# One encoder layer with Fourier mixing and a gated convolutional feed-forward block

A Trainium2 kernel in Tile, and a series of changes to it. Each change is traced through the code, then its result is given.

The kernel normalises the embeddings, mixes tokens with a real DFT over folded even and odd row pairs, adds the scaled residual, normalises again, and runs a gated feed-forward block with a three-tap convolution and a last normalisation. Most products split both operands into a high and a low `F32R` part, and `mm3` accumulates three matmuls per step in PSUM; the up-projection builds each of its 22 trips from seven block products. TensorE fills `bank` tiles in eight PSUM slots, ScalarE and VectorE empty them, GpSimd does elementwise work in SBUF, and DMAs move weights and the DRAM tiles `h1d` and `gd`. Large SBUF tiles share 46 `t4` slots, with seven `t2` and 24 `small` slots beside them. Tracked reads and writes of each tile, DRAM tiles included, order the engines, and a slot is released after the last access of its tile.

## The inputs

The reference program's inputs, by name, type and shape:

~~~text
x: float32 [1, 1024, 1024]
emb_ln_g: float32 [1024]
emb_ln_b: float32 [1024]
fn_w_in: float32 [1, 1024, 1024]
fn_b_in: float32 [1, 1024]
fn_w_out: float32 [1, 1024, 1024]
fn_b_out: float32 [1, 1024]
ssd_w_in: float32 [0, 1024, 6208]
ssd_conv_w: float32 [0, 5, 4096]
ssd_conv_b: float32 [0, 4096]
ssd_a_log_fwd: float32 [0, 32]
ssd_a_log_bwd: float32 [0, 32]
ssd_dt_bias_fwd: float32 [0, 32]
ssd_dt_bias_bwd: float32 [0, 32]
ssd_d: float32 [0, 32]
ssd_norm_g: float32 [0, 2048]
ssd_w_out: float32 [0, 2048, 1024]
ln_tok_g: float32 [1, 1024]
ln_tok_b: float32 [1, 1024]
ff_w_up: float32 [1, 1024, 5632]
ff_conv_w: float32 [1, 3, 5632]
ff_conv_b: float32 [1, 5632]
ff_w_down: float32 [1, 2816, 1024]
ln_ffn_g: float32 [1, 1024]
ln_ffn_b: float32 [1, 1024]
~~~

## The kernel

This version passes the check below.

~~~python
import math
from contextlib import ExitStack
import numpy as np
import concourse.bass as bass
import concourse.tile as tile
from concourse import mybir
from concourse._compat import with_exitstack
F32 = mybir.dt.float32
F32R = mybir.dt.float32r
AF = mybir.ActivationFunctionType
ALU = mybir.AluOpType
P = 128
SEQ = 1024
D = 1024
KT = D // P
G = 8
GD = 128
DFF = 2816
NF = DFF // P
HALF = 512
NFREQ = 514
EPS = 1e-5
ALPHA = 2.0 ** 0.25
def parts(v):
    w = np.ascontiguousarray(v, np.float64).astype(np.float32)
    u = w.view(np.uint32).astype(np.uint64)
    u = (u + 0x7FF + ((u >> 12) & 1)) & 0xFFFFF000
    hi = u.astype(np.uint32).view(np.float32)
    return hi, (np.asarray(v, np.float64) - hi).astype(np.float32)
def constants():
    j = np.arange(1, 64)
    d = np.arange(GD)
    s = 1.0 / math.sqrt(GD)
    ang = 2.0 * np.pi * ((d[:, None] * j[None, :]) % GD) / GD
    ctab = np.concatenate(
        [np.cos(ang), np.ones((GD, 1)), np.where(d % 2 == 0, 1.0, -1.0)[:, None], np.sin(ang)], axis=1
    ) * s
    n = np.arange(HALF)
    k = np.arange(HALF + 1)
    a2 = 2.0 * np.pi * ((n[:, None] * k[None, :]) % SEQ) / SEQ
    cc = np.zeros((HALF, NFREQ))
    cc[:, : HALF + 1] = np.cos(a2) / 32.0
    ss = np.sin(a2[:, :HALF]) / 32.0
    ss[:, 0] = 0.0
    ss[0] = 0.0
    alt = np.zeros((P, NFREQ))
    alt[0, : HALF + 1] = np.where(k % 2 == 0, -1.0, 1.0) / 32.0
    for r in (32, 64, 96):
        alt[r] = alt[0]
    dlt = np.zeros((40, 2))
    dlt[:8, 0] = 32.0
    dlt[32:40, 0] = 32.0
    msk = np.zeros((8, 520))
    for g in range(8):
        msk[g, 2 * g : 2 * g + 2] = 1.0
        msk[g, 16 + 63 * g : 16 + 63 * (g + 1)] = 1.0
    m0 = np.ones((P, 1))
    m0[0] = 0.0
    small = np.concatenate([ctab, np.eye(P), m0, np.full((P, 2), -0.5)], axis=1)
    f = np.float32
    return {
        "c_small": small.astype(f),
        "c_cos": np.stack([v.reshape(4, P, NFREQ) for v in parts(cc)], axis=2),
        "c_sin": np.stack([v.reshape(4, P, HALF) for v in parts(ss)], axis=2),
        "c_alt": alt.astype(f),
        "c_dlt": dlt.astype(f),
        "c_msk": msk.astype(f),
    }
def row_order():
    t = np.arange(HALF)
    r = (SEQ - t) % SEQ
    r[0] = HALF
    return np.concatenate([t, r])
def layout(inp):
    a = {}
    a["x"] = inp["x"][0][row_order()].reshape(8, P, D)
    a["winT"] = inp["fn_w_in"][0].T.reshape(G, GD, D)
    wo = inp["fn_w_out"][0].reshape(G, GD, D)
    a["w1"] = wo[:, 1:64].reshape(4, 126, D)
    a["w2"] = wo[:, :64:-1].reshape(4, 126, D)
    e = wo[:, 0:65:64].reshape(16, D)
    we = np.zeros((80, D), e.dtype)
    for r in (0, 32, 64):
        we[r : r + 16] = e
    a["we"] = we
    up = inp["ff_w_up"][0].reshape(2, KT // 2, P, 2, NF, P)
    a["wup"] = up.transpose(4, 3, 2, 0, 1, 5).reshape(NF, 2, P, D)
    a["wd"] = inp["ff_w_down"][0].reshape(NF, P, D)
    cw = np.concatenate([inp["ff_conv_w"][0], inp["ff_conv_b"][0][None]], axis=0).reshape(4, 2, NF, P)
    a["cols"] = np.concatenate(
        [
            inp["emb_ln_g"].reshape(KT, P).T,
            inp["fn_b_in"][0].reshape(G, P).T,
            inp["ln_tok_g"][0].reshape(KT, P).T,
            inp["ln_tok_b"][0].reshape(KT, P).T,
            cw.transpose(3, 2, 1, 0).reshape(P, NF * 8),
        ],
        axis=1,
    )
    a["rows"] = np.stack(
        [
            inp["emb_ln_g"],
            inp["emb_ln_b"],
            inp["fn_b_out"][0],
            inp["ln_tok_g"][0],
            inp["ln_tok_b"][0],
            inp["ln_ffn_g"][0],
            inp["ln_ffn_b"][0],
        ]
    ).reshape(7, 1, D)
    a.update(constants())
    return {k: np.ascontiguousarray(v) for k, v in a.items()}
@with_exitstack
def encoder_layer(ctx: ExitStack, tc: tile.TileContext, a, out: bass.AP):
    nc = tc.nc
    cpool = ctx.enter_context(tc.tile_pool(name="cpool", bufs=1))
    pool = ctx.enter_context(tc.tile_pool(name="pool", bufs=1))
    ps = ctx.enter_context(tc.tile_pool(name="ps", bufs=8, space=bass.MemoryType.PSUM))
    dram = ctx.enter_context(tc.tile_pool(name="dram", bufs=1, space=bass.MemoryType.DRAM))
    N4, N2 = 46, 7
    def t4(shape, dt, name):
        return pool.tile(shape, dt, name=name, tag="t4", bufs=N4)
    def t2(shape, dt, name):
        return pool.tile(shape, dt, name=name, tag="t2", bufs=N2)
    def st(shape, dt, name):
        return pool.tile(shape, dt, name=name, tag="small", bufs=24)
    def bank(name):
        return ps.tile([P, 512], F32, name=name, tag="bank")
    def raw(ap):
        return ap.bitcast(F32)
    def flat(ap):
        return ap.rearrange("p a b -> p (a b)")
    def lows(lo, src, hi, eng=nc.vector):
        eng.tensor_tensor(out=lo, in0=src, in1=raw(hi), op=ALU.subtract)
    def split(hi, lo, src, eng=nc.vector):
        nc.scalar.copy(out=hi, in_=src)
        lows(lo, src, hi, eng)
    def mm3(outs, lh, ll, rh, rl, first, last, **kw):
        n = len(outs)
        for i in range(n):
            nc.tensor.matmul(outs[i], ll, rh[i], start=first, stop=False, **kw)
        for i in range(n):
            nc.tensor.matmul(outs[i], lh, rl[i], start=False, stop=False, **kw)
        for i in range(n):
            nc.tensor.matmul(outs[i], lh, rh[i], start=False, stop=last, **kw)
    hs = (slice(0, 512), slice(512, 1024))
    small = cpool.tile([P, 2 * P + 3], F32, name="small")
    nc.sync.dma_start(out=small, in_=a["c_small"])
    dft = small[:, 0:P]
    ident = small[:, P : 2 * P]
    m0 = small[:, 2 * P : 2 * P + 1]
    mhalf = small[:, 2 * P + 1 : 2 * P + 3]
    cols = cpool.tile([P, 32 + NF * 8], F32, name="cols")
    nc.sync.dma_start(out=cols, in_=a["cols"])
    def row(i, name):
        t = t4([P, D], F32, name)
        nc.sync.dma_start(out=t, in_=a["rows"][i].broadcast_to([P, D]))
        return t
    def stats(x, name, out):
        bs = st([P, 2, 6], F32, name + "bs")
        for h in range(2):
            nc.vector.bn_stats(out=bs[:, h], in_=x[:, hs[h]])
        nc.vector.bn_aggr(out=out, in_=bs)
    def rstd(mv, name):
        n = mv.shape[1]
        v = st([P, n], F32, name + "v")
        rs = st([P, n], F32, name + "rs")
        nc.vector.tensor_scalar(out=v, in0=mv[:, :, 1], scalar1=EPS, scalar2=None, op0=ALU.add)
        nc.gpsimd.tensor_tensor(out=rs, in0=v, in1=mhalf[:, 0:n], op=ALU.pow)
        return rs
    def center(x, mv, rs, q):
        nc.vector.tensor_scalar(
            out=x, in0=x, scalar1=mv[:, q, 0:1], scalar2=rs[:, q : q + 1], op0=ALU.subtract, op1=ALU.mult
        )
    xt = [None] * 8
    def load_x(i):
        xt[i] = t4([P, D], F32, f"x{i}")
        nc.sync.dma_start(out=xt[i], in_=a["x"][i])
    winT = []
    def load_win(g):
        t = t4([P, D], F32, f"winT{g}")
        nc.sync.dma_start(out=t, in_=a["winT"][g])
        winT.append(t)
    for g in range(4):
        load_win(g)
    load_x(0)
    load_x(4)
    for g in range(4, 8):
        load_win(g)
    load_x(1)
    load_x(5)
    embb = row(1, "embb")
    for i in range(2, 4):
        load_x(i)
        load_x(4 + i)
    eo = [None] * 4
    hT = [None] * 4
    gT = [None] * 4
    mvs = [None] * 8
    def pair_stats(t):
        mv = st([P, 2, 2], F32, f"mv{t}")
        for q in range(2):
            stats(xt[t + 4 * q], f"x{t}{q}", mv[:, q])
        mvs[t] = mv, rstd(mv, f"x{t}")
    def pair_center(t):
        f, r = xt[t], xt[4 + t]
        center(f, *mvs[t], 0)
        center(r, *mvs[t], 1)
        e = t4([P, D], F32, f"e{t}")
        o = t4([P, D], F32, f"o{t}")
        if t == 0:
            nc.vector.scalar_tensor_tensor(out=e, in0=r, scalar=m0, in1=f, op0=ALU.mult, op1=ALU.add)
            nc.vector.scalar_tensor_tensor(out=o, in0=f, scalar=m0, in1=r, op0=ALU.mult, op1=ALU.subtract)
        else:
            nc.vector.tensor_tensor(out=e, in0=f, in1=r, op=ALU.add)
            nc.gpsimd.tensor_tensor(out=o, in0=f, in1=r, op=ALU.subtract)
        eo[t] = (e, o)
        hT[t] = [[t4([P, KT, P], F32R, f"hT{t}{z}{l}") for l in range(2)] for z in range(2)]
    def turn(t, z):
        for q in range(2):
            b = bank(f"tr{t}{z}{q}")
            for i in range(4):
                c0 = (q * 4 + i) * P
                nc.tensor.transpose(out=b[:, i * P : (i + 1) * P], in_=eo[t][z][:, c0 : c0 + P], identity=ident)
            k = slice(4 * q, 4 * q + 4)
            split(flat(hT[t][z][0][:, k]), flat(hT[t][z][1][:, k]), b)
    def residual(t):
        for i in (t, 4 + t):
            nc.vector.tensor_tensor(out=xt[i], in0=xt[i], in1=embg, op=ALU.mult)
            nc.gpsimd.tensor_tensor(out=xt[i], in0=xt[i], in1=bout, op=ALU.add)
    wph = [t4([P, D], F32R, f"wph{kt}") for kt in range(KT)]
    wpl = [t4([P, D], F32R, f"wpl{kt}") for kt in range(KT)]
    wps = {}
    def project(kt, g):
        if g % 4 == 0:
            wps[kt] = bank(f"wps{g}{kt}")
        q = g % 4
        nc.tensor.matmul(
            wps[kt][:, q * P : (q + 1) * P], winT[g][:, kt * P : (kt + 1) * P], dft, start=True, stop=True
        )
    def project_done(kt, half, via_pool):
        b, c, sc = wps[kt], hs[half], cols[:, kt : kt + 1]
        nc.scalar.activation(out=wph[kt][:, c], in_=b, func=AF.Identity, scale=sc)
        if via_pool:
            v = t2([P, 512], F32, f"wpv{kt}")
            nc.scalar.activation(out=v, in_=b, func=AF.Identity, scale=sc)
            nc.gpsimd.tensor_tensor(out=wpl[kt][:, c], in0=v, in1=raw(wph[kt][:, c]), op=ALU.subtract)
        else:
            nc.vector.scalar_tensor_tensor(
                out=wpl[kt][:, c], in0=b, scalar=sc, in1=raw(wph[kt][:, c]), op0=ALU.mult, op1=ALU.subtract
            )
    def groups_of(w):
        return w.rearrange("p (g c) -> p g c", c=P)
    def spread(dst, src, q):
        m = slice(16 + 252 * q, 16 + 252 * (q + 1))
        e = slice(8 * q, 8 * q + 8)
        return (
            (dst[:, m].rearrange("p (g c) -> p g c", c=63), src[:, :, 0:63]),
            (dst[:, e].rearrange("p (g c) -> p g c", c=2), src[:, :, 63:65]),
        )
    def even_part(b):
        return b[:, 0:264].rearrange("p (g c) -> p g c", c=66)
    def mix_even(t):
        g = [t4([P, 2, 520], F32R, f"ge{t}"), t4([P, 2, 504], F32R, f"go{t}")]
        gT[t] = g
        be = [bank(f"be{t}{q}") for q in range(2)]
        he, hl = hT[t][0]
        for kt in range(KT):
            mm3(
                [even_part(x) for x in be],
                he[:, kt],
                hl[:, kt],
                [groups_of(wph[kt])[:, 4 * q : 4 * q + 4, 0:66] for q in range(2)],
                [groups_of(wpl[kt])[:, 4 * q : 4 * q + 4, 0:66] for q in range(2)],
                kt == 0,
                kt == KT - 1,
            )
        def done():
            for q in range(2):
                src = even_part(be[q])
                for hi, sr in spread(g[0][:, 0], src, q):
                    nc.scalar.copy(out=hi, in_=sr)
                for (hi, sr), (lo, _) in zip(spread(g[0][:, 0], src, q), spread(g[0][:, 1], src, q)):
                    lows(lo, sr, hi)
        return done
    def mix_odd(t):
        g = gT[t][1]
        bo = bank(f"bo{t}")
        ho, hl = hT[t][1]
        b3 = bo.rearrange("p (g c) -> p g c", c=64)
        for kt in range(KT):
            mm3(
                [b3],
                ho[:, kt],
                hl[:, kt],
                [groups_of(wph[kt])[:, :, 64:128]],
                [groups_of(wpl[kt])[:, :, 64:128]],
                kt == 0,
                kt == KT - 1,
            )
        def done():
            g3 = [g[:, l].rearrange("p (g c) -> p g c", c=63) for l in range(2)]
            split(g3[0], g3[1], b3[:, :, 1:64])
        return done
    hx = t2([P, KT, 65], F32R, "hx")
    ex = t2([P, 520], F32R, "ex")
    nc.gpsimd.memset(raw(hx), 0.0)
    nc.gpsimd.memset(raw(ex), 0.0)
    def mid_row():
        bx = [bank(f"bx{q}") for q in range(2)]
        for kt in range(KT):
            for l, w in enumerate((wph[kt], wpl[kt])):
                for q in range(2):
                    nc.tensor.matmul(
                        even_part(bx[q])[0:65],
                        hx[:, kt],
                        groups_of(w)[:, 4 * q : 4 * q + 4, 0:66],
                        start=kt == 0 and l == 0,
                        stop=kt == KT - 1 and l == 1,
                    )
        return bx
    def mid_done(bx):
        for r0 in (0, 64):
            for q in range(2):
                src = even_part(bx[q])[r0 : r0 + 1]
                for (hi, sr), (lo, _) in zip(
                    spread(ex[r0 : r0 + 1], src, q), spread(ex[r0 + 32 : r0 + 33], src, q)
                ):
                    split(hi, lo, sr)
    bT = cpool.tile([P, G], F32, name="bT")
    def bias_mul(g):
        nc.gpsimd.tensor_tensor(out=winT[g], in0=winT[g], in1=embb, op=ALU.mult)
    def bias_sum(g):
        nc.scalar.activation(out=winT[g], in_=winT[g], func=AF.Identity, accum_out=bT[:, g : g + 1])
    b8 = t2([40, 520], F32R, "b8")
    def bias_block():
        nc.vector.tensor_tensor(out=bT, in0=bT, in1=cols[:, 8:16], op=ALU.add)
        bb = bank("bb")
        nc.tensor.matmul(bb[:8, :P], bT, dft, start=True, stop=True)
        bs8 = t2([8, P], F32, "bs8")
        nc.scalar.copy(out=bs8, in_=bb[:8, :P])
        msk = t2([8, 520], F32, "msk")
        nc.sync.dma_start(out=msk, in_=a["c_msk"])
        nc.gpsimd.memset(raw(b8), 0.0)
        b8f = t2([8, 520], F32, "b8f")
        for w0, cw, s0 in ((0, 2, 63), (16, 63, 0)):
            m = slice(w0, w0 + 8 * cw)
            nc.vector.tensor_tensor(
                out=b8f[:, m].rearrange("p (g c) -> p g c", c=cw),
                in0=msk[:, m].rearrange("p (g c) -> p g c", c=cw),
                in1=bs8[:, s0 : s0 + cw].unsqueeze(1).broadcast_to([8, 8, cw]),
                op=ALU.mult,
            )
        nc.scalar.copy(out=b8[0:8], in_=b8f)
        lows(b8[32:40], b8f, b8[0:8])
    def table(name, src, n):
        tiles = []
        for t in range(4):
            tt = t4([P, 2, n], F32R, f"{name}{t}")
            nc.gpsimd.dma_start(out=tt, in_=src[t])
            tiles.append(tt)
        return tiles
    for g in range(4):
        for kt in range(KT):
            project(kt, g)
    pair_stats(0)
    for kt in range(KT):
        project_done(kt, 0, kt > 2)
    pair_center(0)
    for g in range(4, 7):
        for kt in range(4):
            project(kt, g)
    pair_stats(1)
    turn(0, 0)
    for kt in range(4):
        project(kt, 7)
    for kt in range(4):
        project_done(kt, 1, False)
    turn(0, 1)
    for kt in range(4, 8):
        for g in range(4, 8):
            project(kt, g)
        project_done(kt, 1, False)
    for g in range(2):
        bias_mul(g)
    pair_center(1)
    for l in range(2):
        nc.scalar.copy(out=hx[:, :, 64 * l : 64 * l + 1], in_=raw(hT[0][1][l][:, :, 0:1]))
    for t in range(4):
        de = mix_even(t)
        if t < 2:
            pair_stats(t + 2)
            for g in range(4 * t + 2, min(4 * t + 6, 8)):
                bias_mul(g)
        if t < 3:
            turn(t + 1, 0)
        de()
        if t < 2:
            pair_center(t + 2)
        do = mix_odd(t)
        if t < 3:
            turn(t + 1, 1)
        do()
        if t < 2:
            for g in range(4 * t, 4 * t + 4):
                bias_sum(g)
        if t == 0:
            embg = row(0, "embg")
            bout = row(2, "bout")
        if t == 1:
            alt = t2([P, NFREQ], F32R, "alt")
            nc.gpsimd.dma_start(out=alt, in_=a["c_alt"])
            dlt = cpool.tile([40, 2], F32R, name="dlt")
            nc.gpsimd.dma_start(out=dlt, in_=a["c_dlt"])
            ctab = table("ct", a["c_cos"], NFREQ)
            nc.scalar.mul(embg, embg, ALPHA)
            nc.vector.scalar_tensor_tensor(out=bout, in0=embb, scalar=ALPHA, in1=bout, op0=ALU.mult, op1=ALU.add)
        if t == 2:
            bx0 = mid_row()
            bias_block()
            mid_done(bx0)
            pte = t2([80, NFREQ], F32R, "pte")
            nc.gpsimd.memset(raw(pte), 0.0)
        if t in (1, 2):
            residual(t - 1)
    wee_f = t4([80, D], F32, "wee_f")
    nc.sync.dma_start(out=wee_f, in_=a["we"])
    wee = t4([80, D], F32R, "wee")
    folds, we, wo = [], [], []
    def fold_load(j):
        ta = t4([126, D], F32, f"w1_{j}")
        tb = t4([126, D], F32, f"w2_{j}")
        nc.sync.dma_start(out=ta, in_=a["w1"][j])
        nc.sync.dma_start(out=tb, in_=a["w2"][j])
        folds.append((ta, tb, t4([126, D], F32, f"wd_{j}")))
    def fold_sums(j):
        ta, tb, td = folds[j]
        nc.vector.tensor_tensor(out=td, in0=ta, in1=tb, op=ALU.subtract)
        nc.gpsimd.tensor_tensor(out=ta, in0=ta, in1=tb, op=ALU.add)
    def fold_split(j, lst, src):
        w = [t4([126, D], F32R, f"wf{len(we)}{len(wo)}{l}") for l in range(2)]
        split(w[0], w[1], src)
        lst.append(w)
    blocks = [slice(0, 128)] + [slice(16 + 126 * j, 142 + 126 * j) for j in range(4)]
    cs = (slice(0, 258), slice(258, 514))
    pt, qt = [], []
    def dft_cos(bi):
        sl = blocks[bi]
        m = sl.stop - sl.start
        bp = [bank(f"bp{bi}{q}") for q in range(2)]
        o2 = [bp[0][:m, 0:258], bp[1][:m, 0:256]]
        for t in range(4):
            ge = gT[t][0]
            mm3(
                o2,
                ge[:, 0, sl],
                ge[:, 1, sl],
                [ctab[t][:, 0, c] for c in cs],
                [ctab[t][:, 1, c] for c in cs],
                t == 0,
                False,
            )
        nc.tensor.matmul(bp[0][:m, 0:2], b8[:, sl], dlt, start=False, stop=False)
        for q in range(2):
            nc.tensor.matmul(o2[q], ex[:, sl], alt[:, cs[q]], start=False, stop=True)
        if bi == 0:
            w = pte
            for q in range(2):
                s16 = o2[q][0:16]
                nc.scalar.copy(out=w[0:16, cs[q]], in_=s16)
                lows(w[32:48, cs[q]], s16, w[0:16, cs[q]])
                nc.scalar.copy(out=w[64:80, cs[q]], in_=s16)
        else:
            w = t4([126, 2, NFREQ], F32R, f"pt{bi}")
            for q in range(2):
                split(w[:, 0, cs[q]], w[:, 1, cs[q]], o2[q])
        pt.append(w)
    def dft_sin(j):
        sl = slice(126 * j, 126 * (j + 1))
        bq = bank(f"bq{j}")
        for t in range(4):
            g = gT[t][1]
            mm3([bq[:126]], g[:, 0, sl], g[:, 1, sl], [stab[t][:, 0]], [stab[t][:, 1]], t == 0, t == 3)
        w = t4([126, 2, HALF], F32R, f"qt{j}")
        split(w[:, 0], w[:, 1], bq[:126])
        qt.append(w)
    for j in range(4):
        fold_load(j)
    stab = table("sn", a["c_sin"], HALF)
    for bi in range(5):
        dft_cos(bi)
        if bi == 0:
            nc.scalar.copy(out=wee, in_=wee_f)
        if bi < 4:
            fold_sums(bi)
        if bi:
            fold_split(bi - 1, wo, folds[bi - 1][2])
        if bi == 1:
            nc.vector.tensor_tensor(out=wee[64:80], in0=wee_f[64:80], in1=raw(wee[64:80]), op=ALU.subtract)
    q5 = t2([126, 5, 65], F32R, "q5")
    nc.gpsimd.memset(raw(q5), 0.0)
    for j in range(4):
        for l in range(2):
            nc.scalar.copy(out=q5[:, j, 64 * l : 64 * l + 1], in_=raw(pt[j + 1][:, l, HALF : HALF + 1]))
    nc.scalar.copy(out=q5[0:80, 4, 0:1], in_=raw(pt[0][:, HALF : HALF + 1]))
    for j in range(4):
        dft_sin(j)
        fold_split(j, we, folds[j][0])
        if j < 2:
            residual(j + 2)
    h1d = dram.tile([8, P, D], F32, name="h1d")
    vt = [[[t4([P, 2, 512], F32, f"v{q}{k2}{s}") for s in range(2)] for k2 in range(2)] for q in range(2)]
    def mid_out():
        b5 = [bank(f"b5{h}") for h in range(2)]
        for j in range(4):
            for l in range(2):
                for h in range(2):
                    nc.tensor.matmul(b5[h][0:65], q5[:, j], we[j][l][:, hs[h]], start=j == 0 and l == 0, stop=False)
        for h in range(2):
            nc.tensor.matmul(b5[h][0:65], q5[0:80, 4], wee[:, hs[h]], start=False, stop=True)
            z = xt[4][0:1, hs[h]]
            for r0 in (0, 64):
                nc.vector.tensor_tensor(out=z, in0=b5[h][r0 : r0 + 1], in1=z, op=ALU.add)
    def out_sin(t):
        kc = slice(t * P, (t + 1) * P)
        bv = [bank(f"bv{t}{h}") for h in range(2)]
        for j in range(4):
            mm3(
                bv,
                qt[j][:, 0, kc],
                qt[j][:, 1, kc],
                [wo[j][0][:, c] for c in hs],
                [wo[j][1][:, c] for c in hs],
                j == 0,
                j == 3,
            )
        for h in range(2):
            q = t2([P, 512], F32, f"q{t}{h}")
            nc.scalar.copy(out=q, in_=bv[h])
            f, r = xt[t][:, hs[h]], xt[4 + t][:, hs[h]]
            nc.gpsimd.tensor_tensor(out=f, in0=f, in1=q, op=ALU.subtract)
            nc.gpsimd.tensor_tensor(out=r, in0=r, in1=q, op=ALU.add)
    bws = {}
    def out_cos(t, part):
        kc = slice(t * P, (t + 1) * P)
        if part == 0:
            bws[t] = [bank(f"bw{t}{h}") for h in range(2)]
            for h in range(2):
                nc.tensor.matmul(bws[t][h], pt[0][:, kc], wee[:, hs[h]], start=True, stop=False)
        for j in (0, 1) if part == 0 else (2, 3):
            mm3(
                bws[t],
                pt[j + 1][:, 0, kc],
                pt[j + 1][:, 1, kc],
                [we[j][0][:, c] for c in hs],
                [we[j][1][:, c] for c in hs],
                False,
                j == 3,
            )
    def out_ln(t):
        mv = [st([P, 1, 2], F32, f"zmv{t}{q}") for q in range(2)]
        ids = (t, 4 + t)
        def adds(q):
            for h in range(2):
                z = xt[ids[q]][:, hs[h]]
                if ids[q] == 4:
                    nc.vector.scalar_tensor_tensor(out=z, in0=bws[t][h], scalar=m0, in1=z, op0=ALU.mult, op1=ALU.add)
                else:
                    nc.vector.tensor_tensor(out=z, in0=z, in1=bws[t][h], op=ALU.add)
        def finish(q, rs):
            center(xt[ids[q]], mv[q], rs, 0)
            nc.sync.dma_start(out=h1d[ids[q]], in_=xt[ids[q]])
        adds(0)
        stats(xt[ids[0]], f"z{t}0", mv[0][:, 0])
        rs0 = rstd(mv[0], f"z{t}0")
        adds(1)
        finish(0, rs0)
        stats(xt[ids[1]], f"z{t}1", mv[1][:, 0])
        finish(1, rstd(mv[1], f"z{t}1"))
    def out_turn(t, s, both=False):
        c = slice(t * P, (t + 1) * P)
        for q in range(2):
            b = bank(f"tt{t}{s}{q}")
            for u in range(4):
                c0 = (q * 4 + u) * P
                nc.tensor.transpose(
                    out=b[:, u * P : (u + 1) * P], in_=xt[4 * s + t][:, c0 : c0 + P], identity=ident
                )
            for u in range(4):
                k = 4 * q + u
                dst = vt[q][u // 2][s][:, u % 2, c]
                src = b[:, u * P : (u + 1) * P]
                g, be = cols[:, 16 + k : 17 + k], cols[:, 24 + k : 25 + k]
                if both and q == 1:
                    nc.vector.tensor_scalar(out=dst, in0=src, scalar1=g, scalar2=be, op0=ALU.mult, op1=ALU.add)
                else:
                    nc.scalar.activation(out=dst, in_=src, func=AF.Identity, scale=g, bias=be)
    raws, sums, ast, bst = {}, {}, {}, {}
    def load_up(j):
        raws[j] = []
        for v in range(2):
            w = t4([P, D], F32, f"wr{j}{v}")
            nc.sync.dma_start(out=w, in_=a["wup"][j, v])
            raws[j].append(w)
    def sub(o, x, y):
        nc.gpsimd.tensor_tensor(out=o, in0=x, in1=y, op=ALU.subtract)
    def prep_sums(j):
        w1, w2 = raws[j]
        s1, s2, s3, s4 = [t2([P, 512], F32, f"s{i}_{j}") for i in range(4)]
        nc.gpsimd.tensor_tensor(out=s1, in0=w2[:, 0:512], in1=w2[:, 512:], op=ALU.add)
        sub(s2, s1, w1[:, 0:512])
        sub(s3, w1[:, 0:512], w2[:, 0:512])
        sub(s4, w1[:, 512:], s2)
        sums[j] = {
            1: w1[:, 0:512],
            2: w1[:, 512:],
            3: s4,
            4: w2[:, 512:],
            5: s1,
            6: s2,
            7: s3,
        }
    def prep(j, which):
        for i in which:
            t = t4([P, 2, 4, P], F32R, f"a{i}_{j}")
            split(flat(t[:, 0]), flat(t[:, 1]), sums[j][i])
            ast[j, i] = t
    v11, v12 = [[vt[0][k2][s] for k2 in range(2)] for s in range(2)]
    v21, v22 = [[vt[1][k2][s] for k2 in range(2)] for s in range(2)]
    ca, cb = slice(0, 256), slice(256, 512)
    full = slice(0, 512)
    s1v, s2v, s4v = [], [], []
    bsrc = {1: v11, 2: v21, 3: v22, 4: s4v, 5: s1v, 6: s2v, 7: v12}
    def prep_b(i, c, eng=nc.vector):
        if i not in bst:
            bst[i] = [[t4([P, 2, 512], F32R, f"b{i}{k2}{l}") for l in range(2)] for k2 in range(2)]
        for k2 in range(2):
            hi, lo = bst[i][k2]
            split(hi[:, :, c], lo[:, :, c], bsrc[i][k2][:, :, c], eng)
    def bsums(t, eng, n=1):
        c = slice(t * P, (t + n) * P)
        if t == 0:
            s1v.extend(t4([P, 2, 512], F32, f"s1v{k2}") for k2 in range(2))
            s2v.extend(t4([P, 2, 512], F32, f"s2v{k2}") for k2 in range(2))
        for k2 in range(2):
            for o, x, y in ((s1v, v12, v11), (s2v, v22, s1v), (v12, v22, v12)):
                eng.tensor_tensor(out=o[k2][:, :, c], in0=x[k2][:, :, c], in1=y[k2][:, :, c], op=ALU.subtract)
    def prod(j, i, b, first, last, c=full):
        t = ast[j, i]
        for kt in range(4):
            rh, rl = bst[i][kt // 2]
            mm3(
                [b[:, c]],
                t[:, 0, kt],
                t[:, 1, kt],
                [rh[:, kt % 2, c]],
                [rl[:, kt % 2, c]],
                first and kt == 0,
                last and kt == 3,
                skip_group_check=not first,
            )
    bx, by, bz, cc = {}, {}, {}, {}
    def add(o, b, x):
        nc.vector.tensor_tensor(out=o, in0=b, in1=x, op=ALU.add)
    def first_two(j):
        if j > 1:
            bx[j] = bank(f"bx{j}")
            prod(j, 1, bx[j], True, True)
            cc[j] = [t4([P, SEQ], F32, f"c{j}{v}") for v in range(2)]
            nc.scalar.copy(out=cc[j][0][:, 0:512], in_=bx[j])
        by[j] = bank(f"by{j}")
        prod(j, 6, by[j], True, True)
    def u2(j):
        c = cc[j][0]
        add(c[:, 512:], by[j], c[:, 0:512])
    load_up(0)
    out_sin(0)
    prep_sums(0)
    mid_out()
    out_cos(0, 0)
    out_cos(0, 1)
    out_ln(0)
    for t in range(1, 4):
        out_sin(t)
        out_cos(t, 0)
        if t == 3:
            prep(0, (1, 2))
            prep_b(1, ca)
            prep_b(2, ca)
            prep_b(5, ca)
            prep(0, (5, 6))
        for s in range(2):
            out_turn(t - 1, s)
        out_cos(t, 1)
        out_ln(t)
        if t < 3:
            bsums(t - 1, nc.vector)
    load_up(1)
    bx[0], by[0], bz[0], bx[1] = [bank(n) for n in ("bx0", "by0", "bz0", "bx1")]
    cc[0] = [t4([P, SEQ], F32, f"c0{v}") for v in range(2)]
    prod(0, 1, bx[0], True, True, ca)
    nc.scalar.copy(out=cc[0][0][:, ca], in_=bx[0][:, ca])
    prod(0, 5, bz[0], True, True, ca)
    prod(0, 2, bx[0], False, True, ca)
    prep_b(6, ca, nc.gpsimd)
    prep_sums(1)
    out_turn(3, 0, True)
    prep_b(1, cb)
    prep_b(2, cb, nc.gpsimd)
    prep(1, (1,))
    prod(0, 6, by[0], True, True, ca)
    out_turn(3, 1, True)
    bsums(2, nc.vector, 2)
    prod(0, 1, bx[0], False, True, cb)
    nc.scalar.copy(out=cc[0][0][:, cb], in_=bx[0][:, cb])
    prep_b(5, cb)
    prep_b(6, cb)
    prod(0, 2, bx[0], False, True, cb)
    prod(1, 1, bx[1], True, True)
    cc[1] = [t4([P, SEQ], F32, f"c1{v}") for v in range(2)]
    prep(1, (2,))
    prep(0, (7,))
    prep_b(7, full)
    nc.scalar.copy(out=cc[1][0][:, 0:512], in_=bx[1])
    prod(0, 5, bz[0], False, True, cb)
    prod(0, 6, by[0], False, True, cb)
    prod(1, 2, bx[1], False, True)
    u2(0)
    for k2 in range(2):
        t = t4([P, 2, 512], F32, f"s4v{k2}")
        nc.gpsimd.tensor_tensor(out=flat(t), in0=flat(v21[k2]), in1=flat(s2v[k2]), op=ALU.subtract)
        s4v.append(t)
    prep(1, (6,))
    prep(0, (4, 3))
    prep_b(4, full, nc.gpsimd)
    prep_b(3, full, nc.gpsimd)
    gd = dram.tile([NF, P, SEQ], F32, name="gd")
    def tap(t, c, w, lo, hi, sh, wi):
        nc.vector.scalar_tensor_tensor(
            out=t[:, lo:hi],
            in0=c[:, lo + sh : hi + sh],
            scalar=w[:, wi : wi + 1],
            in1=t[:, lo:hi],
            op0=ALU.mult,
            op1=ALU.add,
        )
    spill, ct = {}, {}
    def store(j):
        nc.scalar.dma_start(out=gd[j], in_=spill.pop(j))
    def conv_taps(j, v):
        c = cc[j][v]
        t = t4([P, SEQ], F32, f"t{j}{v}")
        w0 = 32 + 8 * j + 4 * v
        w = cols[:, w0 : w0 + 4]
        nc.scalar.activation(out=t, in_=c, func=AF.Identity, scale=w[:, 1:2], bias=w[:, 3:4])
        tap(t, c, w, 1, 513, -1, 0)
        tap(t, c, w, 0, 512, 1, 2)
        tap(t, c, w, 513, 1023, 1, 0)
        tap(t, c, w, 514, 1024, -1, 2)
        tap(t, c, w, 512, 513, 511, 2)
        tap(t, c, w, 1023, 1024, -511, 0)
        ct[j, v] = t
    def conv_done(j):
        tg, tv = ct.pop((j, 0)), ct.pop((j, 1))
        nc.scalar.activation(out=tg, in_=tg, func=AF.Silu)
        nc.gpsimd.tensor_tensor(out=tg, in0=tg, in1=tv, op=ALU.mult)
        spill[j] = tg
    groups = [range(0, 3), range(3, 6)] + [range(k, k + 4) for k in range(6, NF, 4)]
    down_in = {}
    def load_down_raw(k):
        gr = t4([P, SEQ], F32, f"gr{k}")
        nc.sync.dma_start(out=gr, in_=gd[k])
        wr = t4([P, D], F32, f"wdr{k}")
        nc.sync.dma_start(out=wr, in_=a["wd"][k])
        return gr, wr
    def load_down_g(k):
        gr, wr = down_in[k] = down_in.get(k) or load_down_raw(k)
        g = [t4([P, SEQ], F32R, f"g{k}{l}") for l in range(2)]
        split(g[0], g[1], gr)
        return g
    def load_down_w(k):
        wr = down_in.pop(k)[1]
        w = [t4([P, D], F32R, f"wd{k}{l}") for l in range(2)]
        split(w[0], w[1], wr)
        return w
    def load_down(k):
        return load_down_g(k), load_down_w(k)
    acc = []
    def load_acc(i):
        z = t4([P, D], F32, f"acc{i}")
        nc.sync.dma_start(out=z, in_=h1d[i])
        acc.append(z)
    def residual2(i):
        for eng, c in ((nc.vector, slice(0, 384)), (nc.gpsimd, slice(384, 1024))):
            eng.tensor_tensor(out=acc[i][:, c], in0=acc[i][:, c], in1=tokg[:, c], op=ALU.mult)
            eng.tensor_tensor(out=acc[i][:, c], in0=acc[i][:, c], in1=tokb[:, c], op=ALU.add)
    for j in range(NF):
        if j + 2 < NF:
            load_up(j + 2)
        elif j + 2 == NF:
            down_in[0] = load_down_raw(0)
        else:
            for k in (1, 2):
                down_in[k] = load_down_raw(k)
        if j:
            bz[j] = bank(f"bz{j}")
            prod(j, 5, bz[j], True, True)
            if 1 < j < NF - 1:
                prod(j, 2, bx[j], False, True)
        prod(j, 7, by[j], False, True)
        if j == NF - 1:
            prod(j, 2, bx[j], False, True)
        cg, cv = cc[j]
        if j == NF - 1:
            g0 = load_down_g(0)
        add(cv[:, 512:], by[j], cg[:, 0:512])
        add(cv[:, 512:], bz[j], cv[:, 512:])
        if j == NF - 1:
            tokg, tokb = row(3, "tokg"), row(4, "tokb")
            nxt = [(g0, load_down_w(0)), load_down(1), load_down(2)]
            nc.scalar.mul(tokg, tokg, ALPHA)
            nc.scalar.mul(tokb, tokb, ALPHA)
        if j + 1 < NF:
            first_two(j + 1)
            prep(j + 1, (5, 2, 7) if j else (5, 7))
        prod(j, 4, by[j], False, True)
        add(cv[:, 0:512], by[j], cg[:, 0:512])
        nc.scalar.copy(out=cg[:, 0:512], in_=bx[j])
        if 0 < j < NF - 1:
            store(j - 1)
        prod(j, 3, bz[j], False, True)
        add(cg[:, 512:], bz[j], cg[:, 512:])
        if j + 1 < NF:
            u2(j + 1)
            if j + 2 < NF:
                prep_sums(j + 2)
                prep(j + 2, (1, 6))
            prep(j + 1, (4, 3))
        if j == NF - 1:
            for i in range(3):
                load_acc(i)
                residual2(i)
            conv_taps(j - 1, 1)
            conv_done(j - 1)
        conv_taps(j, 0)
        if j < NF - 2:
            conv_taps(j, 1)
            conv_done(j)
    for i in range(3, 8):
        load_acc(i)
    fin = {}
    def down_mm(b, rc, hh, ks, first, last, cs=hs):
        for q, (g, w) in enumerate(ks):
            mm3(
                [b[h][:, 0 : cs[h].stop - cs[h].start] for h in hh],
                g[0][:, rc],
                g[1][:, rc],
                [w[0][:, cs[h]] for h in hh],
                [w[1][:, cs[h]] for h in hh],
                first and q == 0,
                last and q == len(ks) - 1,
            )
    def finish(i):
        mv, rs = fin.pop(i)
        rc = slice(i * P, (i + 1) * P)
        z = acc[i]
        n = 512 if i < 7 else 768
        c, d = slice(0, n), slice(n, 1024)
        nb = st([P, 1], F32, f"nb{i}")
        nc.vector.scalar_tensor_tensor(
            out=z[:, c], in0=z[:, c], scalar=mv[:, 0, 0:1], in1=ffg[:, c], op0=ALU.subtract, op1=ALU.mult
        )
        nc.vector.scalar_tensor_tensor(
            out=nb, in0=mv[:, 0, 0:1], scalar=-1.0, in1=rs, op0=ALU.mult, op1=ALU.mult
        )
        nc.scalar.activation(out=z[:, d], in_=z[:, d], func=AF.Identity, scale=rs, bias=nb)
        nc.vector.scalar_tensor_tensor(
            out=z[:, c], in0=z[:, c], scalar=rs, in1=ffb[:, c], op0=ALU.mult, op1=ALU.add
        )
        nc.gpsimd.tensor_tensor(out=z[:, d], in0=z[:, d], in1=ffg[:, d], op=ALU.mult)
        nc.gpsimd.tensor_tensor(out=z[:, d], in0=z[:, d], in1=ffb[:, d], op=ALU.add)
        if i < 7:
            nc.sync.dma_start(out=out[rc], in_=z)
        else:
            for e in (c, d):
                nc.sync.dma_start(out=out[rc, e], in_=z[:, e])
    for gi, grp in enumerate(groups):
        cur, nxt = nxt, []
        last = gi == len(groups) - 1
        if gi == 1:
            ffg, ffb = row(5, "ffg"), row(6, "ffb")
        bs = {}
        if gi == 0:
            for q in range(len(cur)):
                for i in range(4):
                    if q == 0:
                        bs[i] = [bank(f"dn0{i}{h}") for h in range(2)]
                    rc = slice(i * P, (i + 1) * P)
                    down_mm(bs[i], rc, (0, 1), cur[q : q + 1], q == 0, q == len(cur) - 1)
        for i in range(8):
            rc = slice(i * P, (i + 1) * P)
            if i in bs:
                b = bs[i]
            else:
                cs = hs if not last or i < 7 else (hs[0], slice(512, 768), slice(768, 1024))
                b = [bank(f"dn{gi}{i}{h}") for h in range(len(cs))]
                for hh in [(h,) for h in range(len(cs))] if last and i > 4 else ((0, 1),):
                    down_mm(b, rc, hh, cur, True, True, cs)
            if gi and not last and i % 2 == 0 and i // 2 < len(groups[gi + 1]):
                nxt.append(load_down(groups[gi + 1][i // 2]))
            if gi == 0 and i < 5:
                residual2(i + 3)
            if not last or i < 7:
                cs = hs
            s6 = st([P, len(cs), 6], F32, f"obs{i}")
            for h in range(len(cs)):
                z = acc[i][:, cs[h]]
                nc.vector.tensor_tensor(out=z, in0=z, in1=b[h][:, 0 : cs[h].stop - cs[h].start], op=ALU.add)
                if last:
                    nc.vector.bn_stats(out=s6[:, h], in_=z)
            if last:
                mv = st([P, 1, 2], F32, f"omv{i}")
                nc.vector.bn_aggr(out=mv[:, 0], in_=s6)
                fin[i] = mv, rstd(mv, f"o{i}")
                finish(i)
            if gi == 0 and i == 1:
                conv_taps(NF - 1, 1)
                conv_done(NF - 1)
                store(NF - 2)
            if gi == 0 and i == 3:
                store(NF - 1)
            if gi == 0 and i % 2 == 0 and i // 2 < len(groups[gi + 1]):
                nxt.append(load_down(groups[gi + 1][i // 2]))
def kernel(**inputs):
    from concourse import bacc
    from concourse.bass_utils import run_bass_kernel_spmd
    nc = bacc.Bacc("TRN2", target_bir_lowering=False, num_devices=1)
    arrays = layout({k: np.asarray(v) for k, v in inputs.items()})
    aps = {}
    for name, v in arrays.items():
        aps[name] = nc.dram_tensor(name, v.shape, mybir.dt.from_np(v.dtype), kind="ExternalInput").ap()
    out = nc.dram_tensor("out", (SEQ, D), F32, kind="ExternalOutput").ap()
    with tile.TileContext(nc) as tc:
        et = mybir.EngineType
        with tc.manual_schedule(engines={et.PE, et.DVE, et.Activation, et.Pool}):
            encoder_layer(tc, aps, out)
    res = run_bass_kernel_spmd(nc, [arrays], core_ids=[0])
    y = np.empty((1, SEQ, D), np.float32)
    y[0, row_order()] = res.results[0]["out"]
    return y
~~~

## The check

Each version is built for the chip and then run in the instruction-level simulator with its race detector on. The run must end, and the outputs must be finite and agree with the reference within bounds. A version can fail by a data race (a PSUM bank conflict among them), a semaphore race, a deadlock, NaN or inf, wrong values, a read of memory that it has not written, or a refusal by the build. The simulator fills memory that was never written with NaN and refuses most reads of bytes that still belong to an earlier tile. Tile gives a tile its slot at its first write; tiles of one tag take their slots in the order in which the code first writes them, while other ready work may be reordered; a deadlock over slots is found when the kernel is built.

## Change 1, to the kernel above

~~~diff
--- before.py
+++ after.py
@@ -849,14 +849,14 @@
     for i in range(3, 8):
         load_acc(i)
     fin = {}
-    def down_mm(b, rc, hh, ks, first, last, cs=hs):
+    def down_mm(b, rc, hh, ks, first, last):
         for q, (g, w) in enumerate(ks):
             mm3(
-                [b[h][:, 0 : cs[h].stop - cs[h].start] for h in hh],
+                [b[h] for h in hh],
                 g[0][:, rc],
                 g[1][:, rc],
-                [w[0][:, cs[h]] for h in hh],
-                [w[1][:, cs[h]] for h in hh],
+                [w[0][:, hs[h]] for h in hh],
+                [w[1][:, hs[h]] for h in hh],
                 first and q == 0,
                 last and q == len(ks) - 1,
             )
@@ -864,26 +864,23 @@
         mv, rs = fin.pop(i)
         rc = slice(i * P, (i + 1) * P)
         z = acc[i]
-        n = 512 if i < 7 else 768
-        c, d = slice(0, n), slice(n, 1024)
         nb = st([P, 1], F32, f"nb{i}")
-        nc.vector.scalar_tensor_tensor(
-            out=z[:, c], in0=z[:, c], scalar=mv[:, 0, 0:1], in1=ffg[:, c], op0=ALU.subtract, op1=ALU.mult
-        )
         nc.vector.scalar_tensor_tensor(
             out=nb, in0=mv[:, 0, 0:1], scalar=-1.0, in1=rs, op0=ALU.mult, op1=ALU.mult
         )
+        if i < 7:
+            nc.scalar.activation(out=z, in_=z, func=AF.Identity, scale=rs, bias=nb)
+            nc.vector.tensor_tensor(out=z, in0=z, in1=ffg, op=ALU.mult)
+            nc.gpsimd.tensor_tensor(out=z, in0=z, in1=ffb, op=ALU.add)
+            nc.sync.dma_start(out=out[rc], in_=z)
+            return
+        c, d = slice(0, 640), slice(640, 1024)
         nc.scalar.activation(out=z[:, d], in_=z[:, d], func=AF.Identity, scale=rs, bias=nb)
-        nc.vector.scalar_tensor_tensor(
-            out=z[:, c], in0=z[:, c], scalar=rs, in1=ffb[:, c], op0=ALU.mult, op1=ALU.add
-        )
-        nc.gpsimd.tensor_tensor(out=z[:, d], in0=z[:, d], in1=ffg[:, d], op=ALU.mult)
-        nc.gpsimd.tensor_tensor(out=z[:, d], in0=z[:, d], in1=ffb[:, d], op=ALU.add)
-        if i < 7:
-            nc.sync.dma_start(out=out[rc], in_=z)
-        else:
-            for e in (c, d):
-                nc.sync.dma_start(out=out[rc, e], in_=z[:, e])
+        center(z[:, c], mv, rs, 0)
+        for eng, e in ((nc.vector, c), (nc.gpsimd, d)):
+            eng.tensor_tensor(out=z[:, e], in0=z[:, e], in1=ffg[:, e], op=ALU.mult)
+            eng.tensor_tensor(out=z[:, e], in0=z[:, e], in1=ffb[:, e], op=ALU.add)
+            nc.sync.dma_start(out=out[rc, e], in_=z[:, e])
     for gi, grp in enumerate(groups):
         cur, nxt = nxt, []
         last = gi == len(groups) - 1
@@ -902,10 +899,9 @@
             if i in bs:
                 b = bs[i]
             else:
-                cs = hs if not last or i < 7 else (hs[0], slice(512, 768), slice(768, 1024))
-                b = [bank(f"dn{gi}{i}{h}") for h in range(len(cs))]
-                for hh in [(h,) for h in range(len(cs))] if last and i > 4 else ((0, 1),):
-                    down_mm(b, rc, hh, cur, True, True, cs)
+                b = [bank(f"dn{gi}{i}{h}") for h in range(2)]
+                for hh in ((0,), (1,)) if last and i == 7 else ((0, 1),):
+                    down_mm(b, rc, hh, cur, True, True)
             if gi and not last and i % 2 == 0 and i // 2 < len(groups[gi + 1]):
                 nxt.append(load_down(groups[gi + 1][i // 2]))
             if gi == 0 and i < 5:
@@ -922,12 +918,14 @@
                 mv = st([P, 1, 2], F32, f"omv{i}")
                 nc.vector.bn_aggr(out=mv[:, 0], in_=s6)
                 fin[i] = mv, rstd(mv, f"o{i}")
-                finish(i)
+                if i:
+                    finish(i - 1)
+                if i == 7:
+                    finish(7)
             if gi == 0 and i == 1:
                 conv_taps(NF - 1, 1)
                 conv_done(NF - 1)
                 store(NF - 2)
-            if gi == 0 and i == 3:
                 store(NF - 1)
             if gi == 0 and i % 2 == 0 and i // 2 < len(groups[gi + 1]):
                 nxt.append(load_down(groups[gi + 1][i // 2]))
~~~

The change rewrites `finish` to split columns only for the last row block, runs it one block late, reduces the last group's output to two `hs` halves per block, and issues `store(NF - 1)` right after `store(NF - 2)`. Two things are to be checked: whether `cs` names the two halves held in `b` when block 7 is added, and whether `mv` and `rs` keep their slots until the delayed `finish` reads them.

The branch that allocates `b` no longer assigns `cs`, but `if not last or i < 7:` with `cs = hs` stays. It runs for every block except block 7 of the last group, and block 6 of that group came just before, so `cs` still names `hs`. `b` holds two banks, `down_mm` fills 512 columns of each, and the loop adds them into columns 0:512 and 512:1024. `s6` has two records for two `bn_stats` calls. Name and banks agree.

A last-group block first writes `s6`, `mv`, `v` and `rs`, then `nb` for the block before it. From one block's `mv` to its own `nb`, at most nine `small` tiles are first written, and the tag has 24 slots. A slot is released only after its last reader, so `mv` and `rs` survive the delay.

Blocks 0 to 6 compute `rs * z + nb`, then apply `ffg` and `ffb`. Block 7 reaches the same result with `center` on 0:640 and the activation on 640:1024. `finish(7)` follows `finish(6)`, and `conv_done(NF - 1)` fills `spill` before `store(NF - 1)` pops it.

Verdict: it passes the check.

Result: the version passed the check.

## Change 2, on top of change 1

~~~diff
--- before.py
+++ after.py
@@ -785,15 +785,6 @@
         return w
     def load_down(k):
         return load_down_g(k), load_down_w(k)
-    acc = []
-    def load_acc(i):
-        z = t4([P, D], F32, f"acc{i}")
-        nc.sync.dma_start(out=z, in_=h1d[i])
-        acc.append(z)
-    def residual2(i):
-        for eng, c in ((nc.vector, slice(0, 384)), (nc.gpsimd, slice(384, 1024))):
-            eng.tensor_tensor(out=acc[i][:, c], in0=acc[i][:, c], in1=tokg[:, c], op=ALU.mult)
-            eng.tensor_tensor(out=acc[i][:, c], in0=acc[i][:, c], in1=tokb[:, c], op=ALU.add)
     for j in range(NF):
         if j + 2 < NF:
             load_up(j + 2)
@@ -805,21 +796,18 @@
         if j:
             bz[j] = bank(f"bz{j}")
             prod(j, 5, bz[j], True, True)
-            if 1 < j < NF - 1:
+            if j > 1:
                 prod(j, 2, bx[j], False, True)
         prod(j, 7, by[j], False, True)
-        if j == NF - 1:
-            prod(j, 2, bx[j], False, True)
         cg, cv = cc[j]
         if j == NF - 1:
             g0 = load_down_g(0)
         add(cv[:, 512:], by[j], cg[:, 0:512])
         add(cv[:, 512:], bz[j], cv[:, 512:])
         if j == NF - 1:
+            nxt = [(g0, load_down_w(0)), load_down(1)]
+            conv_taps(j - 1, 1)
             tokg, tokb = row(3, "tokg"), row(4, "tokb")
-            nxt = [(g0, load_down_w(0)), load_down(1), load_down(2)]
-            nc.scalar.mul(tokg, tokg, ALPHA)
-            nc.scalar.mul(tokb, tokb, ALPHA)
         if j + 1 < NF:
             first_two(j + 1)
             prep(j + 1, (5, 2, 7) if j else (5, 7))
@@ -837,17 +825,28 @@
                 prep(j + 2, (1, 6))
             prep(j + 1, (4, 3))
         if j == NF - 1:
-            for i in range(3):
-                load_acc(i)
-                residual2(i)
-            conv_taps(j - 1, 1)
+            nxt.append(load_down(2))
             conv_done(j - 1)
+            store(j - 1)
+            nc.scalar.mul(tokg, tokg, ALPHA)
+            nc.scalar.mul(tokb, tokb, ALPHA)
         conv_taps(j, 0)
-        if j < NF - 2:
+        if j != NF - 2:
             conv_taps(j, 1)
             conv_done(j)
-    for i in range(3, 8):
+    store(NF - 1)
+    acc = []
+    def load_acc(i):
+        z = t4([P, D], F32, f"acc{i}")
+        nc.sync.dma_start(out=z, in_=h1d[i])
+        acc.append(z)
+    def residual2(i):
+        for eng, c in ((nc.vector, slice(0, 384)), (nc.gpsimd, slice(384, 1024))):
+            eng.tensor_tensor(out=acc[i][:, c], in0=acc[i][:, c], in1=tokg[:, c], op=ALU.mult)
+            eng.tensor_tensor(out=acc[i][:, c], in0=acc[i][:, c], in1=tokb[:, c], op=ALU.add)
+    for i in range(8):
         load_acc(i)
+    residual2(0)
     fin = {}
     def down_mm(b, rc, hh, ks, first, last):
         for q, (g, w) in enumerate(ks):
@@ -904,14 +903,12 @@
                     down_mm(b, rc, hh, cur, True, True)
             if gi and not last and i % 2 == 0 and i // 2 < len(groups[gi + 1]):
                 nxt.append(load_down(groups[gi + 1][i // 2]))
-            if gi == 0 and i < 5:
-                residual2(i + 3)
-            if not last or i < 7:
-                cs = hs
-            s6 = st([P, len(cs), 6], F32, f"obs{i}")
-            for h in range(len(cs)):
-                z = acc[i][:, cs[h]]
-                nc.vector.tensor_tensor(out=z, in0=z, in1=b[h][:, 0 : cs[h].stop - cs[h].start], op=ALU.add)
+            if gi == 0 and i < 7:
+                residual2(i + 1)
+            s6 = st([P, 2, 6], F32, f"obs{i}")
+            for h in range(2):
+                z = acc[i][:, hs[h]]
+                nc.vector.tensor_tensor(out=z, in0=z, in1=b[h], op=ALU.add)
                 if last:
                     nc.vector.bn_stats(out=s6[:, h], in_=z)
             if last:
@@ -922,11 +919,6 @@
                     finish(i - 1)
                 if i == 7:
                     finish(7)
-            if gi == 0 and i == 1:
-                conv_taps(NF - 1, 1)
-                conv_done(NF - 1)
-                store(NF - 2)
-                store(NF - 1)
             if gi == 0 and i % 2 == 0 and i // 2 < len(groups[gi + 1]):
                 nxt.append(load_down(groups[gi + 1][i // 2]))
 def kernel(**inputs):
~~~

The change regroups the last up-projection iteration's loads, convolution, stores and `ALPHA` scaling, and moves every `load_acc` and `residual2` after the loop. Two things are to be checked: whether the `t4` tiles first written in the new order can always get one of the 46 slots, and whether `residual2` reaches each `acc[i]` exactly once, after `tokg` and `tokb` are scaled and before the down-projection sum is added.

At the head of trip 21, the `t4` tiles with readers still to come are 20 of `bst` (products 2, 3, 4, 5, 7), five of `ast`, `cc[21][0]`, `cc[20][1]`, `ct[20, 0]` and six raw down-projection tiles: 34. Products 5, 2 and 7 are the last readers of 15 of them, which leaves 19 before `load_down_g(0)` writes.

The following writes, up to `tokg` and `tokb`, raise the count to 26. Products 4 and 3 release ten more. After `store(NF - 1)` there remain 12 split tiles, `tokg` and `tokb`; eight `acc` tiles make 22. Every slot wait looks back to readers printed earlier, and the later groups need at most 43, so 46 slots close no circle.

`nc.scalar.mul` scales `tokg` and `tokb` inside trip 21. `residual2(0)` follows the eight `load_acc` calls, and blocks 0 to 6 of the first group call `residual2(i + 1)`. Each index from 0 to 7 occurs once. Block i's own call precedes the line that adds `b[h]`, so each sum lands on a finished residual.

Verdict: it passes the check.

Result: the version passed the check.

## Change 3, on top of change 1

This one passes the check and is taken as given; a later change starts from it.

~~~diff
--- before.py
+++ after.py
@@ -849,14 +849,14 @@
     for i in range(3, 8):
         load_acc(i)
     fin = {}
-    def down_mm(b, rc, hh, ks, first, last):
+    def down_mm(b, rc, hh, ks, first, last, cs=hs):
         for q, (g, w) in enumerate(ks):
             mm3(
-                [b[h] for h in hh],
+                [b[h][:, 0 : cs[h].stop - cs[h].start] for h in hh],
                 g[0][:, rc],
                 g[1][:, rc],
-                [w[0][:, hs[h]] for h in hh],
-                [w[1][:, hs[h]] for h in hh],
+                [w[0][:, cs[h]] for h in hh],
+                [w[1][:, cs[h]] for h in hh],
                 first and q == 0,
                 last and q == len(ks) - 1,
             )
@@ -906,12 +906,10 @@
                 nxt.append(load_down(groups[gi + 1][i // 2]))
             if gi == 0 and i < 5:
                 residual2(i + 3)
-            if not last or i < 7:
-                cs = hs
-            s6 = st([P, len(cs), 6], F32, f"obs{i}")
-            for h in range(len(cs)):
-                z = acc[i][:, cs[h]]
-                nc.vector.tensor_tensor(out=z, in0=z, in1=b[h][:, 0 : cs[h].stop - cs[h].start], op=ALU.add)
+            s6 = st([P, 2, 6], F32, f"obs{i}")
+            for h in range(2):
+                z = acc[i][:, hs[h]]
+                nc.vector.tensor_tensor(out=z, in0=z, in1=b[h], op=ALU.add)
                 if last:
                     nc.vector.bn_stats(out=s6[:, h], in_=z)
             if last:
@@ -926,6 +924,7 @@
                 conv_taps(NF - 1, 1)
                 conv_done(NF - 1)
                 store(NF - 2)
+            if gi == 0 and i == 3:
                 store(NF - 1)
             if gi == 0 and i % 2 == 0 and i // 2 < len(groups[gi + 1]):
                 nxt.append(load_down(groups[gi + 1][i // 2]))
~~~

## Change 4, on top of change 2

~~~diff
--- before.py
+++ after.py
@@ -808,6 +808,7 @@
             nxt = [(g0, load_down_w(0)), load_down(1)]
             conv_taps(j - 1, 1)
             tokg, tokb = row(3, "tokg"), row(4, "tokb")
+            by[j] = bank(f"by{j}x")
         if j + 1 < NF:
             first_two(j + 1)
             prep(j + 1, (5, 2, 7) if j else (5, 7))
~~~

The change assigns a newly allocated bank to `by[j]` in the last up-projection iteration, between the `cv[:, 512:]` adds and `prod(j, 4, by[j], False, True)`. Two things are to be checked: whether the bank that this product accumulates into holds the sum that `cv[:, 0:512]` needs, and whether the extra `bank` tile can get one of the eight PSUM slots without blocking the later tiles.

Trip 20 calls `first_two(21)`, which puts product 6 into `by[21]` with `start` set on its first matmul, and trip 21 adds product 7. The new line then binds `by[21]` to a tile that nothing has written. `prod(j, 4, by[j], False, True)` passes `first` as False, so all twelve of its matmuls carry `start=False`.

By then the eight slots have been reused trip after trip by full `[P, 512]` product banks. The Trainium skill's page "PSUM — Partial Sum Buffer" states that written bits belong to the physical bank, and that a matmul without the first flag adds wherever a bit is set. The first matmul of product 4 into the `by{j}x` bank therefore reads its addend from bytes an earlier tile still owns, and that read is refused. On a chip, `cv[:, 0:512]` would receive a stale sum and lack products 6 and 7.

For the slots, `bx[21]`, `bz[21]`, the old `by[21]` and the new tile make four of eight. All their readers precede the first-group `dn0` banks, so no allocation is blocked.

Verdict: it reads memory that it has not written, or goes out of bounds.

Result: the version read memory that it had not written, or went out of bounds.

~~~text
RuntimeError: Attempt to read data for psum tensor by21x_5154 (id: 162) accessed memory that's potentially conflicting with
  - bx19_4702 (line 128, id: 153)
~~~

## Change 5, to the kernel above

~~~diff
--- before.py
+++ after.py
@@ -118,6 +118,7 @@
     ps = ctx.enter_context(tc.tile_pool(name="ps", bufs=8, space=bass.MemoryType.PSUM))
     dram = ctx.enter_context(tc.tile_pool(name="dram", bufs=1, space=bass.MemoryType.DRAM))
     N4, N2 = 46, 7
+    CUT = 640
     def t4(shape, dt, name):
         return pool.tile(shape, dt, name=name, tag="t4", bufs=N4)
     def t2(shape, dt, name):
@@ -864,8 +865,7 @@
         mv, rs = fin.pop(i)
         rc = slice(i * P, (i + 1) * P)
         z = acc[i]
-        n = 512 if i < 7 else 768
-        c, d = slice(0, n), slice(n, 1024)
+        c, d = slice(0, CUT), slice(CUT, 1024)
         nb = st([P, 1], F32, f"nb{i}")
         nc.vector.scalar_tensor_tensor(
             out=z[:, c], in0=z[:, c], scalar=mv[:, 0, 0:1], in1=ffg[:, c], op0=ALU.subtract, op1=ALU.mult
~~~

The change replaces the column split in `finish`, 512 for the first seven row blocks and 768 for the last, with one constant `CUT` of 640 for all. Two things are to be checked: whether `c` and `d` together carry each of the 1024 columns through the whole normalisation once, and whether the last block's statistics and output DMAs stay correct with its 512 and 768 accumulation boundaries.

`c` is 0:640 and `d` is 640:1024, disjoint and together all 1024 columns. On `c`, VectorE forms `(z - mean) * ffg`, then `z * rs + ffb`. On `d`, ScalarE forms `rs * z + nb` with `nb = -mean * rs`, and GpSimd multiplies by `ffg` and adds `ffb`. Both chains yield `(z - mean) * rs * ffg + ffb`, and every operand in them is sliced with the same `c` or `d`. Each column goes through once.

Block 7 still accumulates in three pieces, 0:512, 512:768 and 768:1024, using its own `cs`. Each piece is added into `acc[7]` and passed to `bn_stats`, and `bn_aggr` joins the three records of `s6`. Those lines never use `CUT`.

`finish(7)` is called after all three adds, and its first instructions read `mv`, which depends on all three records. The cut at 640 falls inside the second piece, which is already summed in `z`. The two DMAs send `out[rc, e]` for 0:640 and 640:1024, each depending on the last add to its columns, so the row block is written in full.

Verdict: it passes the check.

Result: the version passed the check.

## Change 6, on top of change 3

~~~diff
--- before.py
+++ after.py
@@ -864,7 +864,12 @@
         mv, rs = fin.pop(i)
         rc = slice(i * P, (i + 1) * P)
         z = acc[i]
+        n = 512 if i < 7 else 768
+        c, d = slice(0, n), slice(n, 1024)
         nb = st([P, 1], F32, f"nb{i}")
+        nc.vector.scalar_tensor_tensor(
+            out=z[:, c], in0=z[:, c], scalar=mv[:, 0, 0:1], in1=ffg[:, c], op0=ALU.subtract, op1=ALU.mult
+        )
         nc.vector.scalar_tensor_tensor(
             out=nb, in0=mv[:, 0, 0:1], scalar=-1.0, in1=rs, op0=ALU.mult, op1=ALU.mult
         )
@@ -916,10 +921,7 @@
                 mv = st([P, 1, 2], F32, f"omv{i}")
                 nc.vector.bn_aggr(out=mv[:, 0], in_=s6)
                 fin[i] = mv, rstd(mv, f"o{i}")
-                if i:
-                    finish(i - 1)
-                if i == 7:
-                    finish(7)
+                finish(i)
             if gi == 0 and i == 1:
                 conv_taps(NF - 1, 1)
                 conv_done(NF - 1)
~~~

The change adds a column split and a `scalar_tensor_tensor` using the mean and `ffg` at the start of `finish`, keeps the steps that follow, and calls `finish(i)` directly after block `i`'s statistics. Two things are to be checked: whether every column of `acc[i]` is centred, scaled by `rs`, and given `ffg` and `ffb` exactly once, and whether each `fin` entry is complete when `finish` pops it.

With m the mean, g the gain `ffg` and b the shift `ffb`, a column should become `(z - m) * rs * g + b`. For blocks 0 to 6, the inserted `scalar_tensor_tensor` first turns columns 0:512 into `(z - m) * g`. The kept `nc.scalar.activation` then covers all of `z` with `scale=rs, bias=nb`, where `nb` is `-m * rs`, and the next line multiplies all of `z` by `ffg`. Columns 0:512 end as `((z - m) * g - m) * rs * g + b`: the mean is removed twice and the gain applied twice. Columns 512:1024 follow the right formula.

In block 7, `n` is 768, so the inserted step covers 0:768. Then `c` and `d` are rebound at 640. `center` subtracts the mean again on 0:640 and the activation adds `nb` on 640:768, so the same double application reaches 768 columns.

Each `fin[i]` is set after both halves are added, both `bn_stats` have run and `bn_aggr` and `rstd` are traced; `finish(i)` pops it on the next line. The statistics are complete, but the output columns built from them are wrong.

Verdict: it gives wrong values.

Result: the version gave wrong values.

~~~text
output 0 (1, 1024, 1024): relative error 1.391e+00 (under 2e-2 is asked for); farthest at (0, 905, 335): 40.82234573364258 for 14.035282135009766
~~~

## Change 7, on top of change 2

~~~diff
--- before.py
+++ after.py
@@ -785,6 +785,15 @@
         return w
     def load_down(k):
         return load_down_g(k), load_down_w(k)
+    acc = []
+    def load_acc(i):
+        z = t4([P, D], F32, f"acc{i}")
+        nc.sync.dma_start(out=z, in_=h1d[i])
+        acc.append(z)
+    def residual2(i):
+        for eng, c in ((nc.vector, slice(0, 384)), (nc.gpsimd, slice(384, 1024))):
+            eng.tensor_tensor(out=acc[i][:, c], in0=acc[i][:, c], in1=tokg[:, c], op=ALU.mult)
+            eng.tensor_tensor(out=acc[i][:, c], in0=acc[i][:, c], in1=tokb[:, c], op=ALU.add)
     for j in range(NF):
         if j + 2 < NF:
             load_up(j + 2)
@@ -796,9 +805,11 @@
         if j:
             bz[j] = bank(f"bz{j}")
             prod(j, 5, bz[j], True, True)
-            if j > 1:
+            if 1 < j < NF - 1:
                 prod(j, 2, bx[j], False, True)
         prod(j, 7, by[j], False, True)
+        if j == NF - 1:
+            prod(j, 2, bx[j], False, True)
         cg, cv = cc[j]
         if j == NF - 1:
             g0 = load_down_g(0)
@@ -825,28 +836,16 @@
                 prep(j + 2, (1, 6))
             prep(j + 1, (4, 3))
         if j == NF - 1:
-            nxt.append(load_down(2))
-            conv_done(j - 1)
-            store(j - 1)
-            nc.scalar.mul(tokg, tokg, ALPHA)
-            nc.scalar.mul(tokb, tokb, ALPHA)
+            for i in range(3):
+                load_acc(i)
+                residual2(i)
         conv_taps(j, 0)
         if j != NF - 2:
             conv_taps(j, 1)
             conv_done(j)
     store(NF - 1)
-    acc = []
-    def load_acc(i):
-        z = t4([P, D], F32, f"acc{i}")
-        nc.sync.dma_start(out=z, in_=h1d[i])
-        acc.append(z)
-    def residual2(i):
-        for eng, c in ((nc.vector, slice(0, 384)), (nc.gpsimd, slice(384, 1024))):
-            eng.tensor_tensor(out=acc[i][:, c], in0=acc[i][:, c], in1=tokg[:, c], op=ALU.mult)
-            eng.tensor_tensor(out=acc[i][:, c], in0=acc[i][:, c], in1=tokb[:, c], op=ALU.add)
-    for i in range(8):
+    for i in range(3, 8):
         load_acc(i)
-    residual2(0)
     fin = {}
     def down_mm(b, rc, hh, ks, first, last):
         for q, (g, w) in enumerate(ks):
@@ -903,8 +902,8 @@
                     down_mm(b, rc, hh, cur, True, True)
             if gi and not last and i % 2 == 0 and i // 2 < len(groups[gi + 1]):
                 nxt.append(load_down(groups[gi + 1][i // 2]))
-            if gi == 0 and i < 7:
-                residual2(i + 1)
+            if gi == 0 and i < 5:
+                residual2(i + 3)
             s6 = st([P, 2, 6], F32, f"obs{i}")
             for h in range(2):
                 z = acc[i][:, hs[h]]
~~~

The change loads and processes three `acc` tiles inside the last up-projection iteration, replacing the block with `load_down(2)`, `conv_done(j - 1)`, `store(j - 1)` and the `ALPHA` multiplications, and delays `prod(j, 2, ...)`. Two things are to be checked: whether `gd[NF - 2]` is written before the down-projection loads it, and whether `nxt` covers all of `groups[0]` while `tokg` and `tokb` hold scaled values for `residual2`.

In trip 20, `if j != NF - 2:` skips `conv_done`, so only `ct[20, 0]` is made. Trip 21 still calls `conv_taps(j - 1, 1)`, which makes `ct[20, 1]`, but the block that called `conv_done(j - 1)` and `store(j - 1)` is gone. The other call, under `if 0 < j < NF - 1:`, stores rows 0 to 19, and `store(NF - 1)` after the loop stores row 21. No line writes `gd[20]`.

Row 20 lies in `groups[5]`, and group 4 calls `load_down` for it at block 4. Its `nc.sync.dma_start(out=gr, in_=gd[k])` has no writer to wait for and reads a whole 128 by 1024 row that still holds the fill for unwritten memory, which is NaN.

`nxt` gets `load_down_w(0)` with `g0` and `load_down(1)` only, so row 2 of `groups[0]` never enters the products. `tokg` and `tokb` are never multiplied by `ALPHA` before `residual2`. These two faults give finite wrong sums that only the output comparison can show, while the unwritten row is caught as soon as it is read.

Verdict: it produces NaN or inf.

Result: the version produced NaN or inf.

~~~text
NonfiniteError: gd_2051 has 131072 nan elements, 100%
~~~
